# Moving four pair-blocks of x onto the SP block-load path and interleaving their quarter loads in the fetch order

A Trainium2 kernel in Tile, reviewed for correctness before it was run.

## The reference

~~~python
import numpy as np
def setup_inputs():
    batch, seq, hidden, n_heads = (16, 512, 768, 12)
    head_dim = hidden // n_heads
    return {'x': np.random.randn(batch, seq, hidden).astype(np.float32), 'weight': np.random.randn(hidden, hidden).astype(np.float32), 'cos': np.random.randn(seq, head_dim).astype(np.float32), 'sin': np.random.randn(seq, head_dim).astype(np.float32), 'n_heads': n_heads}
def reference(x: np.ndarray, weight: np.ndarray, cos: np.ndarray, sin: np.ndarray, n_heads: int) -> np.ndarray:
    batch, seq, hidden = x.shape
    head_dim = hidden // n_heads
    y = np.matmul(x, weight)
    y = y.reshape(batch, seq, n_heads, head_dim)
    y1, y2 = (y[..., :head_dim // 2].copy(), y[..., head_dim // 2:].copy())
    cos_exp = cos[np.newaxis, :, np.newaxis, :].copy()
    sin_exp = sin[np.newaxis, :, np.newaxis, :].copy()
    cos1, cos2 = (cos_exp[..., :head_dim // 2].copy(), cos_exp[..., head_dim // 2:].copy())
    sin1, sin2 = (sin_exp[..., :head_dim // 2].copy(), sin_exp[..., head_dim // 2:].copy())
    out1 = y1 * cos1 - y2 * sin1
    out2 = y2 * cos2 + y1 * sin2
    out = np.concatenate([out1, out2], axis=-1)
    return out.reshape(batch, seq, hidden).astype(np.float32)
import numpy as _np_drawn
_drawn = setup_inputs
def setup_inputs():
    _np_drawn.random.seed(54217700)
    return _drawn()
~~~

## The kernel before

This version passed the check below.

~~~python
from contextlib import ExitStack
import numpy as np
import concourse.bass as bass
import concourse.tile as tile
from concourse import mybir
from concourse.bass import ds, ts
from concourse._compat import with_exitstack
FP32 = mybir.dt.float32
FP16 = mybir.dt.float16
MULT = mybir.AluOpType.mult
ADD = mybir.AluOpType.add
class Flow:
    def __init__(self, nc, tc):
        self.nc, self.tc = nc, tc
        self.eng = {
            "pe": nc.tensor, "dve": nc.vector, "act": nc.scalar,
            "pool": nc.gpsimd, "sp": nc.sync,
        }
        self.sems, self.count, self.known, self.order = {}, {}, {}, {}
        self.wrote, self.readby = {}, {}
        self.seen = {e: {} for e in self.eng}
    def sem(self, name):
        if name not in self.sems:
            self.sems[name] = self.tc.alloc_semaphore("f_" + name)
            self.count[name] = 0
        return self.sems[name]
    def do(self, e, make, reads=(), writes=(), dma=None, tick=True, after=0):
        need = {}
        for k in reads:
            for s, v in self.wrote.get(k, {}).items():
                need[s] = max(need.get(s, 0), v)
        for k in writes:
            for d in (self.wrote, self.readby):
                for s, v in d.get(k, {}).items():
                    need[s] = max(need.get(s, 0), v)
        if e == "pe":
            need.pop("pe", None)
            if after:
                need["pe"] = after
        waits = self.settle(e, need)
        for s, v in waits[:-1]:
            self.eng[e].wait_ge(self.sem(s), v)
        i = make(self.eng[e])
        if waits:
            s, v = waits[-1]
            i.wait_op(self.sem(s), v, "sem-ge")
        name, step = (dma, 16) if dma else (e, 1)
        self.sem(name)
        self.order[name] = len(self.order) + sum(self.count.values())
        at = self.count[name] + step
        if tick or dma:
            i.then_inc(self.sems[name], step)
            self.count[name] = at
            self.known[name, at] = dict(self.seen[e])
        for k in reads:
            d = self.readby.setdefault(k, {})
            d[name] = max(d.get(name, 0), at)
        for k in writes:
            self.wrote[k] = {name: at}
            self.readby[k] = {}
        return i
    def settle(self, e, need):
        seen = self.seen[e]
        left = [(s, v) for s, v in need.items() if seen.get(s, 0) < v]
        out = []
        for s, v in left:
            if any(
                (t, u) != (s, v) and self.known.get((t, u), {}).get(s, 0) >= v
                for t, u in left
            ):
                continue
            out.append((s, v))
        for s, v in left:
            seen[s] = max(seen.get(s, 0), v)
            for t, u in self.known.get((s, v), {}).items():
                seen[t] = max(seen.get(t, 0), u)
        return out
    def finish(self, e, keys):
        need = {}
        for k in keys:
            for d in (self.wrote, self.readby):
                for s, v in d.get(k, {}).items():
                    need[s] = max(need.get(s, 0), v)
        need = {s: v for s, v in need.items() if s not in self.eng}
        old = sorted(self.settle(e, need), key=lambda q: -self.order[q[0]])
        for s, v in old[:1] + old[1::2] + old[2::2][::-1]:
            self.eng[e].wait_ge(self.sem(s), v)
@with_exitstack
def kernel_body(
    ctx: ExitStack,
    tc: tile.TileContext,
    x: bass.AP,
    weight: bass.AP,
    cos: bass.AP,
    sin: bass.AP,
    n_heads: int,
    out: bass.AP,
):
    ctx.enter_context(tc.tile_critical(no_gpsimd_drain=True))
    nc = tc.nc
    f = Flow(nc, tc)
    do = f.do
    P = nc.NUM_PARTITIONS
    B, S, H = x.shape
    NH = int(n_heads)
    D = H // NH
    HD = D // 2
    R = 32
    NQ = P // R
    NT = H // (2 * P)
    SB = S // P
    QB = 4
    NG = B * SB // QB
    NTILE = QB * NG
    CHUNKS = [(t, e) for t in range(NT) for e in range(2)]
    LAST = NG - 1
    BLOCKS = {}
    for g in range(5, 14):
        BLOCKS[g, 1] = "pool" if g % 2 == 0 and g >= 4 else "sp"
    BLOCKS[LAST, 1] = "sp"
    BLOCKS[4, 1] = "pool"
    def sbuf(name, shape, dt):
        return nc.alloc_sbuf_tensor(name, shape, dt).ap()
    NX, NB, NBH, NC, NCP, NXT, NXP, NOV = 10, 3, 3, 5, 2, 8, 4, 4
    ident = sbuf("ident", [P, P], FP16)
    cold = sbuf("cold", [P, 512], FP16)
    sin_sb = sbuf("sin_sb", [P, SB, D], FP32)
    csn = sbuf("csn", [P, 2, SB, D], FP32)
    w_raw = sbuf("w_raw", [P, NT, 2, H], FP32)
    w_sb = sbuf("w_sb", [P, NT, 2, H], FP16)
    xs_b = [sbuf(f"xs{i}", [P, H], FP32) for i in range(NX)]
    xb_b = [sbuf(f"xb{i}", [P, 2 * H], FP32) for i in range(NB)]
    xh_b = [sbuf(f"xh{i}", [P, 2 * H], FP16) for i in range(NBH)]
    xc_b = [sbuf(f"xc{i}", [P, H], FP16) for i in range(NC)]
    xd_b = [sbuf(f"xd{i}", [P, 2 * H], FP16) for i in range(NCP)]
    xt_b = [sbuf(f"xt{i}", [P, NT, 2, P], FP16) for i in range(NXT)]
    xp_b = [sbuf(f"xp{i}", [P, 2 * H], FP16) for i in range(NXP)]
    tq_mem = sbuf("tq", [P, 6144], FP32)
    w_flat = w_raw.rearrange("p t e n -> p (t e n)")
    W_HOME = [f"wr{t}{h}" for t, h in CHUNKS]
    def products(at, n, lo, hi):
        mem, base, name = (tq_mem, at, "tq") if at < 6144 else (w_flat, at - 6144, "tw")
        keys = {f"{name}{c // 256}" for j in range(2)
                for c in range(base + j * n + lo, base + j * n + hi, 256)}
        v = mem[:, base : base + 2 * n].rearrange("p (j n) -> p j n", j=2)
        return v[:, :, lo:hi], sorted(keys)
    ident32 = w_flat[:, 3072 : 3072 + P]
    HOMES0, HOMES, HOMESL = (0, 1024, 3072, 4096), (6144, 0, 3072), (0, 1024, 2048, 3072, 4096, 5120)
    ov_b = [sbuf(f"ov{i}", [P, QB * H], FP32) for i in range(NOV)]
    py = nc.alloc_psum_tensor("py", [P, 6 * 512], FP32).ap()
    pt2 = nc.alloc_psum_tensor("pt", [P, 2, 512], FP32).ap()
    pt_b = [pt2[:, i] for i in range(2)]
    HP = P // 2
    def ring(name, n, state={}):
        k = state.get((id(f), name), 0)
        state[id(f), name] = k + 1
        return k % n
    def copy(e, o, i_):
        return lambda eng: (
            eng.copy(out=o, in_=i_) if e == "act" else eng.tensor_copy(out=o, in_=i_)
        )
    def where(i):
        g, s = divmod(i, QB)
        return QB * (g // SB) + s, g % SB
    def pair_of(i):
        return i // QB, (i % QB) // 2
    def is_block(i):
        return pair_of(i) in BLOCKS
    xs, xc, xT = {}, {}, {}
    def load(i, e="sp"):
        b, r = where(i)
        k = ring("xs", NX)
        xs[i] = k
        do(e, lambda eng: eng.dma_start(
            out=xs_b[k], in_=x[b].rearrange("(p r) h -> r p h", r=SB)[r]),
            writes=[f"xs{k}"], dma=f"xs{k}")
    def load_quarter(gh, q):
        g, h = gh
        b, r = where(g * QB + 2 * h)
        e = BLOCKS[gh]
        src = x[b : b + 2].rearrange("b (j a r) (q k) -> r q a (b j) k", r=SB, a=R, q=NQ)
        if q == 0:
            xs[gh] = ring("xh", NBH) if e == "pool" else ring("xb", NB)
        k = xs[gh]
        name = f"xh{k}" if e == "pool" else f"xb{k}"
        buf = xh_b[k] if e == "pool" else xb_b[k]
        dst = buf.rearrange("p (j k) -> p j k", j=2 * NQ)
        do(e, lambda eng: eng.dma_start(out=dst[ts(q, R)], in_=src[r, q]),
           writes=[f"{name}q{q}"], dma=name)
    wv = weight.rearrange("(p t e) n -> t e p n", t=NT, e=2)
    def load_w(c, e="sp"):
        t, h = c
        do(e, lambda eng: eng.dma_start(out=w_raw[:, t, h], in_=wv[t, h]),
           writes=[f"wr{t}{h}"], dma=f"ov{t}_0" if h else f"xb{t}")
    def cast_w(c, e):
        t, h = c
        do(e, copy(e, w_sb[:, t, h], w_raw[:, t, h]),
           reads=[f"wr{t}{h}"], writes=[f"w{t}{h}"])
    def cast(i, e):
        k = xs[i]
        c = ring("xc", NC)
        xc[i] = c
        do(e, copy(e, xc_b[c].rearrange("p (t m e) -> p t m e", t=NT, e=2),
                   xs_b[k].rearrange("p (m t e) -> p t m e", t=NT, e=2)),
           reads=[f"xs{k}"], writes=[f"xc{c}"])
    def turn(i, e):
        c = xc[i]
        k = ring("pt", 2)
        z = ring("xt", NXT)
        src = xc_b[c].rearrange("p (t m e) -> p t e m", t=NT, e=2)
        pt = pt_b[k].bitcast(FP16)[:, 0:H].rearrange("p (t e m) -> p t e m", t=NT, e=2)
        for t, h in CHUNKS:
            do("pe", lambda eng: eng.transpose(pt[:, t, h, :], src[:, t, h, :], ident),
               reads=[f"xc{c}", "ident"], writes=[f"pt{k}"], tick=(t, h) == CHUNKS[-1])
        do(e, copy(e, xt_b[z], pt), reads=[f"pt{k}"], writes=[f"xt{z}"])
        xT[i] = (lambda t, h: xt_b[z][:, t, h, :], f"xt{z}")
    def turn_rows(i, e):
        c = xc[i]
        z = ring("xt", NXT)
        src = xc_b[c].rearrange("p (t m e) -> p t e m", t=NT, e=2)
        pts = [pt_b[r].bitcast(FP16)[:, 0 : H // 2].rearrange(
            "p (t e m) -> p t e m", t=NT, e=2) for r in range(2)]
        for t, h in CHUNKS:
            for r in range(2):
                rows = ts(r, HP)
                do("pe", lambda eng: eng.transpose(
                    pts[r][:, t, h, :], src[rows, t, h, :], ident[rows, rows]),
                    reads=[f"xc{c}", "ident"], writes=[f"pt{r}"], tick=(t, h) == CHUNKS[-1])
        do(e, copy(e, xt_b[z].rearrange("p t e (r m) -> p r (t e) m", r=2),
                   pt2.bitcast(FP16)[:, :, 0 : H // 2].rearrange("p r (c m) -> p r c m", m=HP)),
           reads=["pt0", "pt1"], writes=[f"xt{z}"])
        xT[i] = (lambda t, h: xt_b[z][:, t, h, :], f"xt{z}")
    def cast_pair(gh, e="act"):
        k = xs[gh]
        c = ring("xd", NCP)
        xc[gh] = c
        do(e, copy(e, xd_b[c].rearrange("p (t j e) -> p t j e", t=NT, e=2),
                   xb_b[k].rearrange("p (j t e) -> p t j e", t=NT, e=2)),
           reads=[f"xb{k}q{q}" for q in range(NQ)], writes=[f"xd{c}"])
    def turn_pair(gh):
        g, h = gh
        z = ring("xp", NXP)
        dst = xp_b[z].bitcast(FP32)
        if BLOCKS[gh] == "pool":
            k = xs[gh]
            src = xh_b[k].bitcast(FP32).rearrange("p (j t) -> p t j", t=NT)
            rd = [f"xh{k}q{q}" for q in range(NQ)]
        else:
            c = xc[gh]
            src, rd = xd_b[c].bitcast(FP32), [f"xd{c}"]
        v = xp_b[z].rearrange("p (t m e) -> p t e m", t=NT, e=2)
        do("dve", lambda eng: eng.transpose(out=dst, in_=src), reads=rd, writes=[f"xp{z}"])
        for s in (0, 1):
            xT[g * QB + 2 * h + s] = (
                lambda t, e, s=s: v[:, t, e, ts(s, P)], f"xp{z}")
    def units(g):
        if g < LAST:
            at = [0, 512, 1536, 2048, 3072] if g < LAST - 3 else range(0, 3073, 512)
            if g == LAST - 3:
                at = [0, 512, 1536, 2048, 2560, 3072]
            return [(c, z, py[:, c:z], [f"ps{b}" for b in range(c // 512, z // 512)], "pool")
                    for c, z in zip(at, at[1:])]
        u = [(0, 512, py[:, 0:512], ["ps0"], "pool")]
        for e in ("hold", "pool") * 3 + ("dve", "pe", "pool", "dve"):
            b, c, w = len(u) % 8, u[-1][1], 256
            home = pt_b[b - 6] if 6 <= b else py[:, ts(b, 512)]
            u.append((c, c + w, home[:, 0:w], [f"pt{b - 6}" if 6 <= b else f"ps{b}"], e))
        return u
    def pieces(g, s):
        out_, lo = [], s * H
        for c0, c1, ps, banks, _ in units(g):
            step = 512 if len(banks) > 1 else c1 - c0
            for k, b in enumerate(banks):
                a, z = max(lo, c0 + k * step), min(lo + H, c0 + (k + 1) * step)
                if a < z:
                    out_.append((a, z, ps[:, a - c0 : z - c0], b))
        return out_
    def mm_piece(i, piece, c, start, stop, tick):
        g, s = divmod(i, QB)
        a, z, ps, bank = piece
        get, key = xT[i]
        t, h = c
        do("pe", lambda eng: eng.matmul(
            ps, get(t, h), w_sb[:, t, h, a - s * H : z - s * H], start=start, stop=stop),
            reads=[key, f"w{t}{h}"], writes=[bank], tick=tick)
    LAG = 1024
    closed = {}
    def walk(pair, r):
        g, h = divmod(pair, 2)
        for bank in ((0, 1, 2) if r == 0 else (2, 0, 1)):
            opens = (r == 0) == (bank < 2)
            lo = h * 1536 + bank * 512
            parts = [(lo, lo + 512)] if bank != 1 else [(lo, lo + 256), (lo + 256, lo + 512)]
            for a, z in parts:
                i = g * QB + a // H
                for c in CHUNKS:
                    yield z - a, (g, i, a, z, r, c, opens,
                                  opens and (a, c) == (lo, CHUNKS[0]),
                                  c == CHUNKS[-1], z == lo + 512)
    def one(g, i, a, z, r, c, opens, start, ends, whole):
        s, rows, (t, h), bank = i % QB, ts(r, HP), c, a // 512
        get, key = xT[i]
        after = closed[g, bank] if not opens and c == CHUNKS[0] else 0
        do("pe", lambda eng: eng.matmul(
            py[:, a:z], get(t, h)[rows], w_sb[rows, t, h, a - s * H : z - s * H],
            start=start, stop=not opens and ends and whole, skip_group_check=True),
            reads=[key, f"w{t}{h}"], writes=[f"ps{bank}"], tick=ends, after=after)
        if ends and whole and opens:
            closed[g, bank] = f.count["pe"]
        if ends and whole and not opens:
            ready.setdefault(g, set()).add(bank)
    ready, roped = {}, set()
    lines = [[], []]
    at = [0, LAG]
    def both(upto):
        while True:
            n = [(at[r], r) for r in (0, 1) if lines[r]]
            if not n or min(n)[0] >= upto:
                return
            r = min(n)[1]
            cols, what = lines[r].pop(0)
            at[r] += cols
            one(*what)
            g = what[0]
            for u in units(g):
                k = g, u[0]
                if k not in roped and {b for b in range(u[0] // 512, u[1] // 512)} <= ready.get(g, set()):
                    roped.add(k)
                    rope(g, u)
    ov_of = {}
    late, after_all, tq_of, held = [], [], [0], []
    def rope_split(g, u):
        c0, c1, ps, banks, _ = u
        w, r, n = c1 - c0, g % SB, len(late)
        nh, o = w // D, ov_of[g]
        kq, ks = ("ps3", "ps5")[n], f"xs{n}"
        q = py[:, ts((3, 5)[n], 512)][:, 0:w]
        sn = xs_b[n][:, 0:w]
        for out_, j, key in ((sn, 1, ks), (q, 0, kq)):
            do("dve", lambda eng: eng.tensor_tensor(
                out=out_.rearrange("p (h d) -> p h d", d=D),
                in0=ps.rearrange("p (h d) -> p h d", d=D),
                in1=csn[:, j, r, :].unsqueeze(1).broadcast_to((P, nh, D)),
                op=MULT), reads=banks + ["csn"], writes=[key])
        def add():
            do("dve", lambda eng: eng.tensor_tensor(
                out=ov_b[o][:, ds(c0, w)].rearrange("p (h t d) -> p h t d", t=2, d=HD),
                in0=q.rearrange("p (h t d) -> p h t d", t=2, d=HD),
                in1=sn.rearrange("p (h t d) -> p h t d", t=2, d=HD)[:, :, ::-1, :],
                op=ADD), reads=[kq, ks], writes=[f"ov{o}c{c}" for c in range(c0, c1, 64)])
        late.append(add)
    def rope(g, u):
        c0, c1, ps, banks, adder = u
        w, r = c1 - c0, g % SB
        nh = w // D
        whole = 0 < g and (g, c0 // 1536) < (LAST - 4, 1)
        if adder == "dve":
            rope_split(g, u)
            return
        if 0 < g < LAST:
            lo = c0 % 1536
            if lo == 0:
                tq_of[0] = HOMES[ring("tq", len(HOMES))]
            tq, keys = products(tq_of[0], 1536, lo, lo + w)
            if tq_of[0] >= 6144:
                keys = keys + W_HOME
        elif held:
            tq, keys = products(held[0], 512, 256, 512)
        else:
            homes = HOMESL if g else HOMES0
            home = homes[ring(f"tq{g}", len(homes))]
            if adder == "hold":
                held.append(home)
            tq, keys = products(home, 512, 0, 256) if adder == "hold" else products(home, w, 0, w)
        do("dve", lambda eng: eng.tensor_tensor(
            out=tq.rearrange("p j (h d) -> p j h d", d=D),
            in0=ps.rearrange("p (h d) -> p h d", d=D)
            .unsqueeze(1).broadcast_to((P, 2, nh, D)),
            in1=csn[:, :, r, :].unsqueeze(2).broadcast_to((P, 2, nh, D)),
            op=MULT), reads=banks + ["csn"], writes=keys)
        if g not in ov_of:
            ov_of[g] = ring("ov", NOV)
        o = ov_of[g]
        if whole:
            if c0 % 1536 == 0:
                return
            c0, w = c0 - 512, 1536
            tq, keys = products(tq_of[0], 1536, 0, 1536)
        if adder == "hold":
            return
        if held:
            c0, w = c0 - 256, 512
            tq, keys = products(held.pop(), 512, 0, 512)
        def add():
            do(adder, lambda eng: eng.tensor_tensor(
                out=ov_b[o][:, ds(c0, w)].rearrange("p (h t d) -> p h t d", t=2, d=HD),
                in0=tq[:, 0].rearrange("p (h t d) -> p h t d", t=2, d=HD),
                in1=tq[:, 1].rearrange("p (h t d) -> p h t d", t=2, d=HD)[:, :, ::-1, :],
                op=ADD), reads=[q for q in keys if q not in W_HOME], writes=[f"ov{o}c{c}" for c in range(c0, c1, 64)])
        def add_pe():
            halves = tq[:, 0], tq[:, 1].rearrange("p (h t d) -> p h t d", t=2, d=HD)[:, :, ::-1, :]
            ps = py[:, 2048 : 2048 + w]
            for j in range(2):
                do("pe", lambda eng: eng.matmul(ps, ident32, halves[j], start=j == 0, stop=j == 1),
                   reads=keys + ["ident32"], writes=["ps4"], tick=j == 1)
            do("act", copy("act", ov_b[o][:, ds(c0, w)], ps), reads=["ps4"],
               writes=[f"ov{o}c{c}" for c in range(c0, c1, 64)])
        if adder == "pe":
            after_all.append(add_pe)
            late.pop(0)()
            late.append(lambda: None)
        else:
            add()
    def store(g, c0, c1, e):
        o = ov_of[g]
        b, r = where(g * QB)
        s0, s1 = c0 // H, -(-c1 // H)
        dst = out.rearrange("b (p r) h -> r p b h", r=SB)[r, :, b + s0 : b + s1]
        src = ov_b[o].rearrange("p (b h) -> p b h", b=QB)[:, s0:s1]
        if (c1 - c0) % H:
            dst = dst[:, 0, c0 - s0 * H : c1 - s0 * H]
            src = src[:, 0, c0 - s0 * H : c1 - s0 * H]
        do(e, lambda eng: eng.dma_start(out=dst, in_=src),
           reads=[f"ov{o}c{c}" for c in range(c0, c1, 64)],
           dma=f"xs{c0 // 256 % NX}" if (c1 - c0) % H else f"ov{o}_{c0}")
    do("dve", lambda eng: eng.memset(cold, 0.0), writes=["cold"])
    do("pool", lambda eng: eng.memset(ident, 0.0), writes=["ident"])
    do("pool", lambda eng: eng.affine_select(
        out=ident, in_=ident, compare_op=mybir.AluOpType.not_equal, fill=1.0,
        base=0, pattern=[[-1, P]], channel_multiplier=1), writes=["ident"])
    order = [0, 1, "w0", 2, "w1", "w2", 3, "w3", "w4", "w5"]
    for k in order:
        if isinstance(k, int):
            load(k)
        else:
            load_w(CHUNKS[int(k[1])])
    do("sp", lambda eng: eng.dma_start(
        out=csn[:, 0], in_=cos.rearrange("(p r) d -> p r d", r=SB)), writes=["cos"], dma="ov3_0")
    do("sp", lambda eng: eng.dma_start(
        out=sin_sb, in_=sin.rearrange("(p r) d -> p r d", r=SB)), writes=["sin"], dma="ov3_1536")
    fetch, quarters = [], []
    soon = [p for p in sorted(BLOCKS) if BLOCKS[p] == "sp"]
    for i in range(QB, NTILE):
        if soon and i >= max(2, soon[0][0] - 1) * QB:
            quarters += [(soon[0], q) for q in (0, 2, 1, 3)]
            soon.pop(0)
        if not is_block(i):
            fetch.append(i)
            for _ in range(2 if i == QB * (LAST - 1) else 1):
                if quarters:
                    fetch.append(quarters.pop(0))
        elif quarters and quarters[0][0] == pair_of(i):
            fetch.append(quarters.pop(0))
    fetched = [0]
    xs_used, xb_used = [0], [0]
    xs_sent, xb_sent = [4], [0]
    def pump():
        while fetched[0] < len(fetch):
            j = fetch[fetched[0]]
            if isinstance(j, int):
                if xs_sent[0] - xs_used[0] >= NX:
                    return
                load(j)
                xs_sent[0] += 1
            else:
                if j[1] == 0:
                    if xb_sent[0] - xb_used[0] >= NB:
                        return
                    xb_sent[0] += 1
                load_quarter(*j)
            fetched[0] += 1
    WARM = 12
    warmed = [0]
    def warm(k):
        for _ in range(k):
            b = warmed[0] % 6
            do("pe", lambda eng: eng.matmul(
                py[:, ts(b, 512)], cold[:, 0:P], cold, start=True, stop=warmed[0] < WARM - 6),
                reads=["cold"], writes=[f"ps{b}"], tick=False)
            warmed[0] += 1
    def mm0(i, c):
        last = c == CHUNKS[-1]
        ps = pieces(0, i)
        for p in ps:
            a, z, _, bank = p
            stop = last and (z % 512 == 0)
            mm_piece(i, p, c, False, stop, tick=last or p is ps[-1])
    def castx(i, e):
        cast(i, e)
        xs_used[0] += 1
    U0 = units(0)
    warm(9)
    castx(0, "act")
    turn(0, "dve")
    castx(1, "act")
    warm(3)
    turn(1, "dve")
    castx(2, "act")
    cast_w(CHUNKS[0], "dve")
    for i in (0, 1):
        mm0(i, CHUNKS[0])
    turn(2, "act")
    castx(3, "act")
    for c in CHUNKS[1:3]:
        cast_w(c, "dve")
        for i in (0, 1):
            mm0(i, c)
    for c in CHUNKS[:2]:
        mm0(2, c)
    turn(3, "act")
    mm0(2, CHUNKS[2])
    for c in CHUNKS[3:5]:
        cast_w(c, "dve")
        for i in (0, 1, 2):
            mm0(i, c)
    cast_w(CHUNKS[5], "dve")
    do("dve", lambda eng: eng.tensor_copy(
        out=csn[:, 1, :, 0:HD], in_=sin_sb[:, :, HD:D]), reads=["sin"], writes=["csn1"])
    do("dve", lambda eng: eng.tensor_scalar_mul(
        out=csn[:, 1, :, HD:D], in0=sin_sb[:, :, 0:HD], scalar1=-1.0),
        reads=["sin", "csn1", "cos"], writes=["csn"])
    assert not quarters
    pump()
    rows_on = [False]
    state = {"cast": 4, "turn": 4, "bturn": 0, "pool": 0}
    pairs = sorted(BLOCKS)
    pool_pairs = [p for p in pairs if BLOCKS[p] == "pool"]
    def casts(upto, most=NTILE):
        while state["cast"] < min(upto, NTILE) and most > 0:
            most -= 1
            i = state["cast"]
            state["cast"] += 1
            if not is_block(i):
                castx(i, "act")
            elif i % 2 == 0 and BLOCKS[pair_of(i)] == "sp" and pair_of(i) not in xc:
                cast_pair(pair_of(i))
                xb_used[0] += 1
            pump()
    def turns(upto, most=NTILE):
        while state["turn"] < min(upto, NTILE) and most > 0:
            i = state["turn"]
            state["turn"] += 1
            if not is_block(i):
                most -= 1
                (turn_rows if rows_on[0] else turn)(i, "act")
    def bturns(upto):
        while state["bturn"] < len(pairs):
            gh = pairs[state["bturn"]]
            if gh[0] * QB + 2 * gh[1] >= upto:
                return
            turn_pair(gh)
            state["bturn"] += 1
    def pool_loads(upto):
        while state["pool"] < len(pool_pairs):
            gh = pool_pairs[state["pool"]]
            if gh[0] * QB + 2 * gh[1] >= upto:
                return
            for q in (0, 2, 1, 3):
                load_quarter(gh, q)
            state["pool"] += 1
    stores = {}
    for g in range(LAST):
        for h in (0, 2):
            i = QB * (g + 1) + h
            q = (g, h * H, (h + 2) * H, "act")
            if g < 3:
                i += g + 1
            elif g < LAST - 4:
                i += QB + (1 if g in (3, LAST - 5) else 2)
            elif g < LAST - 2:
                i = QB * (LAST - 2) + 2 * (g - LAST + 4) + h // 2
            else:
                q = q[:3] + ("sp",)
            stores.setdefault(i, []).append(q)
    C_AHEAD, T_AHEAD, B_AHEAD, P_AHEAD = 5, 3, 4, 20
    ROWS = QB * LAST - 2
    for i in (0, 1):
        mm0(i, CHUNKS[5])
    rope(0, U0[0])
    rope(0, U0[1])
    mm0(2, CHUNKS[5])
    rope(0, U0[2])
    casts(6)
    for c in CHUNKS[:3]:
        mm0(3, c)
    turns(5)
    for c in CHUNKS[3:5]:
        mm0(3, c)
    turns(6)
    mm0(3, CHUNKS[5])
    rope(0, U0[3])
    casts(8)
    for i in range(QB, NTILE):
        g, s = divmod(i, QB)
        us = units(g)
        done_to = (s + 1) * H
        rows_on[0] = QB <= i <= QB * LAST
        if i == QB * (LAST - 2) + 2:
            cast_pair((LAST, 1))
            xb_used[0] += 1
        if i < ROWS:
            if s % 2 == 0:
                for r in range(2):
                    lines[r].extend(walk(i // 2, r))
            for n in range(1, 4):
                both((i - QB) * 4608 + n * 1536)
                if n == (1 if i > QB else 2):
                    turns(i + T_AHEAD, 1)
        if i == ROWS:
            both(NTILE * 4608)
        for n, p in enumerate(pieces(g, s)) if i >= ROWS else ():
            a, z, _, bank = p
            if n == 1 and i < QB * LAST:
                turns(i + T_AHEAD, 1)
            for c in CHUNKS:
                mm_piece(i, p, c, c == CHUNKS[0], c == CHUNKS[-1],
                         tick=c == CHUNKS[-1])
            for u in us:
                if u[1] == z:
                    rope(g, u)
        bturns(i + (B_AHEAD if i < QB * (LAST - 2) else 9))
        if i == 2 * QB:
            do("pool", lambda eng: eng.tensor_copy(out=ident32, in_=ident),
               reads=["ident"], writes=["ident32", "wr20"])
        turns(i + 1 + (T_AHEAD if i > QB else 2), 1)
        casts(i + 1 + (C_AHEAD if i > QB else 4), 1 + i % 2)
        pool_loads(i + P_AHEAD)
        for q in stores.get(i, ()):
            store(*q)
        if g == LAST:
            if s == 2:
                store(g, 0, H, "sp")
            if s == 3:
                store(g, H, 2 * H, "act")
    nc.gpsimd.drain()
    store(LAST, 2048, 3 * H, "sp")
    store(LAST, 2 * H, 2048, "sp")
    for add in after_all + late:
        add()
    store(LAST, 3 * H, 3 * H + 256, "act")
    store(LAST, 3 * H + 256, 3 * H + 512, "sp")
    store(LAST, 3 * H + 512, 4 * H, "sp")
    f.finish("act", [f"ov{o}c{c}" for o in range(NOV) for c in range(0, QB * H, 64)])
_INS = ['x', 'weight', 'cos', 'sin', 'n_heads']
_OUTS = [((16, 512, 768), 'float32')]
_NUMBERS = {'n_heads': 12}
def kernel(**inputs):
    import numpy as _np
    import concourse.bacc as _bacc
    import concourse.tile as _tile
    from concourse import mybir as _mybir
    from concourse.bass_utils import run_bass_kernel_spmd as _run
    nc = _bacc.Bacc("TRN2", target_bir_lowering=False, num_devices=1)
    arrays, args = {}, []
    for name in _INS:
        if name in _NUMBERS:
            args.append(_NUMBERS[name])
            continue
        a = _np.ascontiguousarray(inputs[name])
        if a.dtype.kind in "iu":
            a = a.astype(_np.int64)
        arrays[f"in_{name}_dram"] = a
        args.append(nc.dram_tensor(f"in_{name}_dram", a.shape, _mybir.dt.from_np(a.dtype), kind="ExternalInput").ap())
    for i, (shape, dtype) in enumerate(_OUTS):
        dt = _mybir.dt.from_np(_np.dtype(dtype))
        args.append(nc.dram_tensor(f"out_{i}_dram", shape, dt, kind="ExternalOutput").ap())
    with _tile.TileContext(nc) as tc:
        kernel_body(tc, *args)
    r = _run(nc, [arrays], core_ids=[0])
    got = tuple(r.results[0][f"out_{i}_dram"] for i in range(len(_OUTS)))
    return got[0]
~~~

## The change

The change takes pairs (8,1), (10,1) and (12,1) off the GpSimd casting loads and turns pair (10,0) from two single tiles into a block. All four become SP block loads that are cast by ScalarE and transposed by VectorE. Their quarters enter the fetch list at the place of their own tiles, two per tile. The pairs already on SP keep their early prefetch, and the existing rings, counters and dependency tracker are reused unchanged.

~~~diff
--- before.py
+++ after.py
@@ -118,8 +118,11 @@
     for g in range(5, 14):
         BLOCKS[g, 1] = "pool" if g % 2 == 0 and g >= 4 else "sp"
     BLOCKS[LAST, 1] = "sp"
     BLOCKS[4, 1] = "pool"
+    DIRECT = ((8, 1), (10, 0), (10, 1), (12, 1))
+    for p in DIRECT:
+        BLOCKS[p] = "sp"
     def sbuf(name, shape, dt):
         return nc.alloc_sbuf_tensor(name, shape, dt).ap()
     NX, NB, NBH, NC, NCP, NXT, NXP, NOV = 10, 3, 3, 5, 2, 8, 4, 4
     ident = sbuf("ident", [P, P], FP16)
@@ -438,9 +441,9 @@
         out=csn[:, 0], in_=cos.rearrange("(p r) d -> p r d", r=SB)), writes=["cos"], dma="ov3_0")
     do("sp", lambda eng: eng.dma_start(
         out=sin_sb, in_=sin.rearrange("(p r) d -> p r d", r=SB)), writes=["sin"], dma="ov3_1536")
     fetch, quarters = [], []
-    soon = [p for p in sorted(BLOCKS) if BLOCKS[p] == "sp"]
+    soon = [p for p in sorted(BLOCKS) if BLOCKS[p] == "sp" and p not in DIRECT]
     for i in range(QB, NTILE):
         if soon and i >= max(2, soon[0][0] - 1) * QB:
             quarters += [(soon[0], q) for q in (0, 2, 1, 3)]
             soon.pop(0)
@@ -448,8 +451,10 @@
             fetch.append(i)
             for _ in range(2 if i == QB * (LAST - 1) else 1):
                 if quarters:
                     fetch.append(quarters.pop(0))
+        elif pair_of(i) in DIRECT:
+            fetch += [(pair_of(i), q) for q in ((0, 2), (1, 3))[i % 2]]
         elif quarters and quarters[0][0] == pair_of(i):
             fetch.append(quarters.pop(0))
     fetched = [0]
     xs_used, xb_used = [0], [0]
~~~

## The check

The check is the build for the chip, then a run in the instruction-level simulator with its race detector on. The run must end, and the outputs must be finite and agree with the reference within bounds. The ways it can end:

A. it passes
B. a data race: two accesses to the same memory (SBUF, PSUM or DRAM) that nothing orders, a PSUM bank conflict among them
C. a semaphore race: a wait that different increments can meet, or an increment or clear that is not ordered with a wait and can change what the wait sees
D. deadlock or hang: instructions wait on each other for ever, whether the build finds the cycle, the simulator stops, or the run times out
E. NaN or inf turns up in an output or on the way
F. wrong values: finite, but they differ from the reference by more than the check allows
G. a read of memory that was never written or still holds another tile's data, or an access out of bounds
H. the build refuses the kernel: no space, an operand or instruction that the hardware rules do not allow, or a check of the builder such as low-precision accumulation
I. the chip stops the program with an error

## The review, before the run

**Fetch list.** `soon` now yields (5,1), (7,1), (9,1), (11,1), (13,1), (15,1), prefetched about one group early. The DIRECT pairs come at their own tiles. Around group 8 the list reads: 32, (9,1)q0, 33, (9,1)q2, (8,1)q0 q2 q1 q3, 36, (9,1)q1, 37, (9,1)q3, (10,0)×4, (10,1)×4, 44, (11,1)q0.

**xb slots.** `ring("xb", NB)` hands out slots in load order:
- (5,1)→0, (7,1)→1, (9,1)→2
- (8,1)→0, (10,0)→1, (10,1)→2
- (11,1)→0, (13,1)→1, (12,1)→2, (15,1)→0

Casts go in tile order: (5,1), (7,1), (8,1), (9,1), (10,0), (10,1), and so on. The gate `xb_sent[0] - xb_used[0] >= NB` only counts, so it is sound only if slots are freed in the order they were taken. Loading (9,1) before (8,1) but casting it after breaks that.

**Trip by trip.** From i=5 on, iteration i casts tile i+5.
- Iteration 17 casts (5,1). The pump sends (8,1) and the rest of (9,1), and stops with sent 4, used 1.
- Iteration 25 casts (7,1). The pump sends (10,0) into slot 1, which is free, and stops at (10,1)q0 with sent 5, used 2.
- Iteration 29 casts (8,1), so used is 3 and 5−3=2 passes the gate. (10,1) goes into slot 2, which still holds (9,1). `cast_pair((9,1))` comes only at iteration 33.

The xs limit does not delay this. Tile 37 is load index 27 and needs 18 casts, which were reached long before.

**What orders the overwrite.** The new load finds no reader in `readby` for `xb2q0`, only the earlier write. All four quarters share semaphore `xb2`, which starts at 16 from the weight load. (9,1) q0, q2, q1, q3 record 32, 48, 64, 80.

Nobody has waited on those values, so `settle` drops nothing. SP therefore emits waits `xb2 >= 32`, 48, 64 and 80 for the four (10,1) quarters. The wait for 32 can be met by any one of four outstanding, mutually unordered DMAs. The Trainium skill's page on DMA says completions on one issuing queue are not FIFO, and that in-flight DMAs should not share a semaphore.

Before the change such partial waits never arose. The cast always waited for the full count, and a reload inherited that through `known[act]`.

**If the detector let it through.** The cast of (9,1) would wait for 144 and read the data of (10,1). Tiles 38 and 39 would then be finite and badly wrong.

**Checked and found safe**
- Other xb reuses: (11,1) over (8,1), (13,1) over (10,0), (12,1) over (10,1) and (15,1) over (11,1) all follow the cast of the old pair.
- xd, `NCP`=2: (8,1) is turned at 31 before (10,0) is cast at 35. (9,1) is turned at 35 before (10,1) is cast at 37.
- xp, 4 slots: (11,1) takes slot 0 long after (8,1) was consumed.
- Every `xs[...]` lookup exists when cast. (15,1) is fully issued at iteration 41 and cast at 54. `assert not quarters` holds.
- Pool now handles (4,1) and (6,1) only, each with its own xh slot.
- (10,0) indexing: `where(40)` gives b=8, r=2, and `x[8:10]` is the right pair. SBUF size is unchanged.
- No wait cycle: SP's loads wait only on earlier loads or on casts already emitted.
- PSUM banks, rope and stores are untouched.

**Least trust:** the pump gate together with the per-slot semaphore `xb2` at the load of (10,1). It is a semaphore race first, with wrong values behind it.

Chances: A 2%, B 8%, C 52%, D 2%, E 1%, F 32%, G 1%, H 1%, I 1%.

Forecast: C

## The result

The version failed with a semaphore race.

~~~text
SemaphoreRace: SP (I-1222) waits for semaphore $110 f_xb2 >= 32, which can be met by SP (I-493) (incremented it to 32) and also by SP (I-800) (incremented it to 80): on hardware the wait may pass after either.
~~~

## The repair

A later version passed the same check. Against the failing version:

~~~diff
--- before.py
+++ after.py
@@ -119,7 +119,7 @@
         BLOCKS[g, 1] = "pool" if g % 2 == 0 and g >= 4 else "sp"
     BLOCKS[LAST, 1] = "sp"
     BLOCKS[4, 1] = "pool"
-    DIRECT = ((8, 1), (10, 0), (10, 1), (12, 1))
+    DIRECT = ((8, 0), (8, 1), (10, 0), (10, 1), (12, 1))
     for p in DIRECT:
         BLOCKS[p] = "sp"
     def sbuf(name, shape, dt):
~~~

## Why

**The fault.** Two things combine: the order in which block pairs enter `fetch`, and a gate that counts slots without looking at which ones are free.

The new branch `elif pair_of(i) in DIRECT:` puts a pair at its own tiles. Pairs left in `soon` still become due one group early, and (9,1) enters one quarter after each single tile. At i=32 `soon` yields (9,1). Tiles 32 and 33 are single, so the list runs 32, (9,1)q0, 33, (9,1)q2, the four quarters of (8,1), 36, (9,1)q1, 37, (9,1)q3. Pair (9,1) takes its slot before (8,1) but is cast after it.

`ring("xb", NB)` with NB=3 gives (5,1)→0, (7,1)→1, (9,1)→2, (8,1)→0, (10,0)→1, (10,1)→2. The gate is `if xb_sent[0] - xb_used[0] >= NB:`. From i=6 on, trip i casts tile i+5:
- Trip 9 casts tile 14, which lets tile 32 and (9,1)q0 go. Trip 10 adds q2.
- Trip 17 casts (5,1). The pump sends (8,1) and the last two quarters of (9,1).
- Trip 25 casts (7,1). (10,0) goes into slot 1.
- Trip 29 casts (8,1). Now sent is 5 and used is 3, so (10,1) goes into slot 2, which still holds (9,1). The cast of (9,1) belongs to trip 33.

**The message.** Semaphore `xb2` stands at 16 after the weight load (`dma=f"ov{t}_0" if h else f"xb{t}"`, t=2, h=0). The quarters of (9,1) raise it to 32 (q0), 48 (q2), 64 (q1) and 80 (q3).

For (10,1)q0, `do` finds no reader of `xb2q0`, only the write recorded at 32. No earlier wait covers it, so SP waits for `f_xb2 >= 32`. That is I-1222. The values 32 and 80 fit q0 and q3 of (9,1) for I-493 and I-800.

No wait orders those loads against each other, so either completion may satisfy the wait. In the version before the change, load order and cast order agreed. A reload then waited on the cast, which had itself waited for the full count, and `settle` dropped the partial values.

**The repair.** Its one line adds (8,0) to `DIRECT`. Tiles 32 and 33 become block tiles, so the branch that appends a prefetched quarter after a single tile does not run there. The list becomes (8,0), (8,1), 36, (9,1)q0, 37, (9,1)q2, then q1 and q3 at tiles 38 and 39.

Slots become (5,1)→0, (7,1)→1, (8,0)→2, (8,1)→0, (9,1)→1, (10,0)→2, (10,1)→0, (11,1)→1, (13,1)→2, (12,1)→0, (15,1)→1. Each reuse needs exactly the count reached by casting the slot's old pair. For example, (10,1) needs four casts and the fourth is (8,1), the holder of slot 0.

This cures the early overwrite for this table and does not merely quiet the check. The gate still counts, and four quarters still share one semaphore. (13,1) still loads ahead of (12,1), which is harmless because only (15,1) follows, into slot 1. A different `BLOCKS` table could bring the fault back.

**Not settled.** The instruction numbers are matched to loads by their values only. The message names two of the four loads and does not say why. No run shows the values that the failing version would have computed.

## On a chip

Harm is to be expected, though it was not run: by the code, SP waits only for the earlier loads into slot 2 and not for the cast of (9,1), so that cast would read the data of (10,1) and tiles 38 and 39 would come out wrong. The wait itself is unsafe too: the Trainium skill's page on DMA says that loads in flight on one semaphore can fill each other's counts and that completion on one issuing engine is not FIFO.

## The review in hindsight

The forecast was right in letter and in place. The deciding step was setting slot order beside cast order: "The gate `xb_sent[0] - xb_used[0] >= NB` only counts, so it is sound only if slots are freed in the order they were taken." Following the gate trip by trip to sent 5, used 3 then showed (10,1) entering slot 2 with (9,1) uncast.

The second good step was asking what the tracker would emit in that state. The review found no reader in `readby`, only recorded writes, and worked out the values 32, 48, 64 and 80 with the weight load's 16 included. The tool's 32 and 80 agree with it. That is why it put the semaphore race ahead of the wrong values, which were otherwise the natural guess. It also checked the later reuses of the slots one by one, and the count bears them out. Its "only if" is stricter than the code needs, since the repaired version still loads (13,1) before (12,1) and casts it after, but that did not affect the forecast.

## What to carry to other kernels

When a change reorders loads into a ring of buffers, write out slot order and release order side by side, because a gate that counts sent minus used is not tied to a particular slot, and where the two orders differ it can let a load into a slot that is still in use. Check each reuse against the particular pair that holds the slot. When several DMAs in flight share one semaphore, a wait for less than the full count does not say which of them has landed, so find every place where a tracker could emit such a wait.
